# A change to a kernel

A Trainium2 kernel in Tile. Each change is traced through the code before it is run; then its result is given, and at the end why.

## The inputs

From the reference program:

~~~python
D_MODEL = 1024
BATCH = 1
SEQ = 1024
DEPTH = 1
HEAD_DIM = 64
N_Q_HEADS = 8
N_KV_HEADS = 2
Q_REP = N_Q_HEADS // N_KV_HEADS
ATTN_WIDTH = N_Q_HEADS * HEAD_DIM
KV_WIDTH = N_KV_HEADS * HEAD_DIM
WINDOW = 128
ATTN_BLOCK = 128
N_GMLP_GROUPS = 8
GMLP_WIDTH = D_MODEL - ATTN_WIDTH
GMLP_GROUP_DIM = GMLP_WIDTH // N_GMLP_GROUPS
CHUNK = 128
MIX_WIDTH = ATTN_WIDTH + GMLP_WIDTH
IN_WIDTH = ATTN_WIDTH + 2 * KV_WIDTH + 2 * GMLP_WIDTH
N_EXPERTS = 32
TOP_K = 4
D_FF = D_MODEL
SWIGLU_LIMIT = 7.0
SWIGLU_ALPHA = 1.702
MOE_BLOCK = 128
LN_EPS = 1e-5
DEEPNORM_ALPHA = (2.0 * DEPTH) ** 0.25
DEEPNORM_BETA = (8.0 * DEPTH) ** -0.25
NEG_INF = -1e30
kernel_name = "hybrid_swa_sink_gmlp_moe_deepnorm"
~~~

The reference program's inputs, by name, type and shape:

~~~text
x: float32 [1, 1024, 1024]
w_in: float32 [1, 1024, 1792]
b_in: float32 [1, 1792]
sinks: float32 [1, 8]
ln_v_g: float32 [1, 512]
ln_v_b: float32 [1, 512]
w_spatial: float32 [1, 8, 128, 128]
b_spatial: float32 [1, 8, 128]
w_out: float32 [1, 1024, 1024]
b_out: float32 [1, 1024]
ln1_g: float32 [1, 1024]
ln1_b: float32 [1, 1024]
w_router: float32 [1, 1024, 32]
b_router: float32 [1, 32]
w_gate: float32 [1, 32, 1024, 1024]
b_gate: float32 [1, 32, 1024]
w_up: float32 [1, 32, 1024, 1024]
b_up: float32 [1, 32, 1024]
w_down: float32 [1, 32, 1024, 1024]
b_down: float32 [1, 32, 1024]
ln2_g: float32 [1, 1024]
ln2_b: float32 [1, 1024]
~~~

## The kernel

This version passes the check below. Parts that the changes do not touch are left out, as marked.

~~~python
import math
from contextlib import ExitStack
import concourse.bass as bass
import concourse.tile as tile
from concourse import mybir
from concourse._compat import with_exitstack
F32 = mybir.dt.float32
F32R = mybir.dt.float32r
F16 = mybir.dt.float16
I32 = mybir.dt.int32
AF = mybir.ActivationFunctionType
OP = mybir.AluOpType
AX = mybir.AxisListType
PSUM = bass.MemoryType.PSUM
DRAM = bass.MemoryType.DRAM
S, D, NB = 1024, 1024, 8
ALPHA = 2.0 ** 0.25
EPS = 1e-5
NEG = -1e30
SENT = -3.0e38
BIG = 3.0e38
NE = 32
LIMIT = 7.0
HS, WS, ZS = 2.0 ** 4, 2.0 ** 10, 2.0 ** 8
G2S = 2.0 ** 11
CAP = [256, 244, 216, 204, 192, 186, 180, 172, 164, 160, 154, 150, 148, 144, 140, 136,
       132, 130, 126, 124, 120, 118, 114, 110, 106, 104, 102, 98, 96, 92, 88, 80]
ORDER = [r for i in range(NE // 2) for r in (i, NE - 1 - i)]
CAP = [CAP[r] for r in ORDER]
NFL = NE * 12
class Layer:
    def __init__(self, tc, ctx, a):
        self.tc, self.nc, self.a = tc, tc.nc, a
        self.base = ctx.enter_context(tc.tile_pool(name="base", bufs=1))
        self.dram = ctx.enter_context(tc.tile_pool(name="dram", bufs=1, space=DRAM))
    def consts(self):
        nc, p, a = self.nc, self.base, self.a
        self.iden = p.tile([128, 128], F32, name="iden")
        ones = p.tile([128, 128], F32, name="ones")
        nc.gpsimd.memset(ones, 1.0)
        nc.gpsimd.affine_select(self.iden, ones, pattern=[[-1, 128]], compare_op=OP.is_equal, fill=0.0,
                                base=0, channel_multiplier=1)
        self.amask = p.tile([128, 2, 128], F32, name="amask")
        nc.gpsimd.memset(self.amask, 0.0)
        nc.gpsimd.affine_select(self.amask[:, 0], self.amask[:, 0], pattern=[[1, 128]], compare_op=OP.is_gt,
                                fill=NEG, base=0, channel_multiplier=-1)
        nc.gpsimd.affine_select(self.amask[:, 1], self.amask[:, 1], pattern=[[-1, 128]], compare_op=OP.is_ge,
                                fill=NEG, base=0, channel_multiplier=1)
        self.i4 = p.tile([128, 32], F32, name="i4")
        nc.gpsimd.tensor_copy(self.i4, self.iden[:, 0:32])
        for g in range(1, 4):
            nc.gpsimd.tensor_add(self.i4, self.i4, self.iden[:, 32 * g:32 * g + 32])
        self.mhalf = p.tile([128, 8], F32, name="mhalf")
        nc.gpsimd.memset(self.mhalf, -0.5)
        self.iden16 = p.tile([128, 128], F16, name="iden16")
        nc.gpsimd.tensor_copy(self.iden16, self.iden)
        self.ones16 = p.tile([128, 128], F16, name="ones16")
        nc.gpsimd.memset(self.ones16, 1.0)
        self.below = p.tile([128, 128], F16, name="below")
        nc.gpsimd.affine_select(self.below, self.ones16, pattern=[[1, 128]], compare_op=OP.is_gt, fill=0.0,
                                base=0, channel_multiplier=-1)
        self.iota1 = p.tile([128, 256], F16, name="iota1")
        nc.gpsimd.iota(self.iota1, pattern=[[1, 256]], base=1, channel_multiplier=0,
                       allow_small_or_imprecise_dtypes=True)
        self.dummy = p.tile([128, 2], F32, name="dummy")
        nc.gpsimd.iota(self.dummy[:, 0:1], pattern=[[1, 1]], base=S, channel_multiplier=1,
                       allow_small_or_imprecise_dtypes=True)
        nc.gpsimd.tensor_scalar(self.dummy[:, 1:2], self.dummy[:, 0:1], -1.0, None, op0=OP.mult)
        self.tri = p.tile([96, 32], F32, name="tri")
        self.ibd = p.tile([96, 96], F32, name="ibd")
        nc.sync.dma_start(self.ibd, a["slots"])
        for g in range(3):
            gs = slice(32 * g, 32 * g + 32)
            nc.gpsimd.affine_select(self.tri[gs], ones[gs, 0:32], pattern=[[-1, 32]], compare_op=OP.is_gt,
                                    fill=0.0, base=0, channel_multiplier=1)
        self.ecol = p.tile([32, 1], F16, name="ecol")
        nc.gpsimd.iota(self.ecol, pattern=[[1, 1]], base=0, channel_multiplier=1,
                       allow_small_or_imprecise_dtypes=True)
        self.LG = p.tile([128, NB, 36], F32, name="LG")
        nc.gpsimd.memset(self.LG, SENT)
        self.T8 = p.tile([128, NB, 8], F32, name="T8")
        nc.gpsimd.memset(self.T8, SENT)
        self.M = p.tile([128, NB, NE], F16, name="M")
        self.cum = p.tile([128, NB + 1, NE], F16, name="cum")
        nc.gpsimd.memset(self.cum[:, 0], 0.0)
        self.TS = p.tile([96, NB, 128], F16, name="TS")
        self.FH = p.tile([128, NB], F32, name="FH")
        self.htab = self.dram.tile([S + 128, 2 * D], F16, name="htab")
        self.h32 = self.dram.tile([S + 128, D], F32, name="h32")
        self.acc = self.dram.tile([S + 128, D], F32, name="acc")
    def load_consts_a(self):
        nc, p, a = self.nc, self.keep, self.a
        self.bT = p.tile([128, 9], F32, name="bT")
        nc.gpsimd.dma_start(self.bT, a["b_t"])
        self.sink = p.tile([128, 8], F32, name="sink")
        nc.gpsimd.dma_start(self.sink, a["sink"].to_broadcast([128, 8]))
    def row(self, pool, name, n, eng=None):
        t = pool.tile([128, n], F32, name=name)
        (eng or self.nc.gpsimd).dma_start(t, self.a[name].to_broadcast([128, n]))
        return t
    def phase_a(self):
        tc, nc, a = self.tc, self.nc, self.a
        p = self.keep
        pa = self.pa
        ps = self.psa
        self.q = p.tile([128, 4, S], F32, name="q")
        self.kbd = p.tile([128, 2, S], F32, name="kbd")
        self.v = p.tile([128, NB, 128], F32, name="v")
        self.u = p.tile([128, 4, S], F32, name="u")
        self.g = p.tile([128, NB, 512], F32, name="g")
        nc.gpsimd.memset(self.kbd[0:64, 1], 0.0)
        nc.gpsimd.memset(self.kbd[64:128, 0], 0.0)
        zero = pa.tile([128, S], F32, name="zero")
        nc.gpsimd.memset(zero, 0.0)
        nc.gpsimd.dma_start(self.htab[S:], zero.bitcast(F16))
        nc.gpsimd.dma_start(self.h32[S:], zero)
        nc.gpsimd.dma_start(self.acc[S:], zero)
        xh, xl = {}, {}
        def load_x(h):
            xr = pa.tile([128, 8, 512], F32, name="raw", bufs=1)
            for k in range(0, 8, 2):
                nc.sync.dma_start(xr[:, k:k + 2], a["x_t"][h, :, k:k + 2])
            return xr
        def split_x(h, xr, k):
            t = pa.tile([128, 512], F32R, name="xh", bufs=10)
            nc.scalar.activation(t, xr[:, k], AF.Copy)
            xh[h, k] = t
            l = pa.tile([128, 512], F32R, name="xl", bufs=10)
            nc.vector.tensor_sub(l, xr[:, k], t.bitcast(F32))
            xl[h, k] = l
        def load_w(pc):
            kind, c0, n = pc
            if kind == "T":
                w = pa.tile([128, 8, 128 * n], F32, name="rw", bufs=2)
                for i in range(n):
                    nc.sync.dma_start(w[:, :, 128 * i:128 * i + 128], a["w_t"][c0 + i])
            else:
                w = pa.tile([128, 8, 320], F32, name="rw", bufs=2)
                nc.sync.dma_start(w, a["w_m"][c0])
            return w
        def split_w(pc, w):
            n = w.shape[2]
            wh = pa.tile([128, 8, n], F32R, name="wh", bufs=2)
            wl = pa.tile([128, 8, n], F32R, name="wl", bufs=2)
            for k in range(0, 8, 4):
                nc.scalar.activation(wh[:, k:k + 4], w[:, k:k + 4], AF.Copy)
                nc.vector.tensor_sub(wl[:, k:k + 4], w[:, k:k + 4], wh[:, k:k + 4].bitcast(F32))
            return wh, wl
        PIECES = [("T", 0, 2), ("T", 2, 2), ("T", 4, 1), ("M", 0, 0), ("M", 1, 0), ("T", 5, 2), ("T", 7, 2)]
        seq = [(h, pc) for h in range(2) for pc in PIECES]
        self.bvg = self.row(pa, "b_vg", 640)
        self.lvg = self.row(pa, "ln_vg", 512)
        self.lvb = self.row(pa, "ln_vb", 512)
        raw = {0: load_w(PIECES[0])}
        xr = {0: load_x(0)}
        raw[1] = load_w(PIECES[1])
        W = {0: split_w(PIECES[0], raw[0])}
        for k in range(8):
            split_x(0, xr[0], k)
        def t_chunk(h, pc, i, wh, wl):
            c = pc[1] + i
            pt = ps.tile([128, 512], F32, name="pt", bufs=4)
            cs = slice(128 * i, 128 * i + 128)
# ... lines 164 to 176 left out
        def m_block(h, pc, t, wh, wl):
            b = 4 * h + t
            pm = ps.tile([128, 512], F32, name="pt", bufs=4)
            ts = slice(128 * t, 128 * t + 128)
            for k in range(8):
                nc.tensor.matmul(pm[:, :320], xh[h, k][:, ts], wh[:, k], start=(k == 0), stop=False)
                nc.tensor.matmul(pm[:, :320], xl[h, k][:, ts], wh[:, k], start=False, stop=False)
                nc.tensor.matmul(pm[:, :320], xh[h, k][:, ts], wl[:, k], start=False, stop=(k == 7))
            if pc[1] == 0:
                nc.vector.tensor_add(self.v[:, b], pm[:, :128], self.bvg[:, :128])
                nc.vector.tensor_add(self.g[:, b, :192], pm[:, 128:320], self.bvg[:, 128:320])
            else:
                nc.vector.tensor_add(self.g[:, b, 192:], pm[:, :320], self.bvg[:, 320:])
                nc.scalar.activation(self.g[:, b], self.g[:, b], AF.Gelu_apprx_tanh)
                self.ln_v(b)
        for i, (h, pc) in enumerate(seq):
            if i + 1 < len(seq):
                if i + 1 == len(PIECES):
                    split_x(1, xr[1], 0)
                    split_x(1, xr[1], 1)
                W[i + 1] = split_w(seq[i + 1][1], raw.pop(i + 1))
            if i + 2 < len(seq):
                raw[i + 2] = load_w(seq[i + 2][1])
            if i == 1:
                xr[1] = load_x(1)
            wh, wl = W.pop(i)
            if pc[0] == "T":
                for j in range(pc[2]):
                    t_chunk(h, pc, j, wh, wl)
            else:
                for t in range(4):
                    m_block(h, pc, t, wh, wl)
            if i + 1 == len(PIECES):
                for k in range(2, 8):
                    split_x(1, xr[1], k)
    def ln_v(self, b):
        nc, pa = self.nc, self.pa
        g = self.g[:, b].rearrange("p (a d) -> p a d", d=64)
        st = pa.tile([128, 4, 8], F32, name="lnst", bufs=2)
        sq = pa.tile([128, 8, 64], F32, name="lnsq", bufs=2)
        def bc(x):
            return x[:, :, None].to_broadcast([128, 8, 64])
# ... lines 219 to 228 left out
    def phase_b(self):
        tc, nc, a = self.tc, self.nc, self.a
        pb, ps = self.pb, self.psb
        woh = pb.tile([128, 8, D], F32R, name="woh")
        wol = pb.tile([128, 8, D], F32R, name="wol")
        wsT = pb.tile([128, 8, 128], F32, name="wsT")
# ... lines 235 to 238 left out
        bs = pb.tile([128, 4, 128], F32, name="bs")
# ... lines 240 to 244 left out
        wr = pb.tile([128, 8, 32], F32, name="wr")
        nc.gpsimd.dma_start(wr, a["w_r"])
        def wo_piece(n):
            w = pb.tile([128, 8, 128], F32, name="t4k", bufs=3)
            nc.sync.dma_start(w, a["w_o"][n])
            return w
        def wo_split(n, w):
            cs = slice(128 * n, 128 * n + 128)
            nc.scalar.activation(woh[:, :, cs], w, AF.Copy)
            nc.vector.tensor_sub(wol[:, :, cs], w, woh[:, :, cs].bitcast(F32))
        P, ST, MX, XB, H = {}, {}, {}, {}, {}
        def load_xb(b):
            x = pb.tile([128, D], F32, name="xb", bufs=2)
            nc.sync.dma_start(x, a["x"][b])
            nc.scalar.mul(x, x, ALPHA)
            nc.gpsimd.tensor_add(x, x, bout)
            XB[b] = x
        PT, PO, PG, MH, HT, PL, TK = {}, {}, {}, {}, {}, {}, {}
        def scores(b):
# ... lines 264 to 267 left out
            s = P[b] = pb.tile([128, 4, 2, 256], F32, name="s", bufs=1)
            st = ST[b] = pb.tile([128, 5, 8], F32, name="st", bufs=2)
            for c in range(4):
                pp = ps.tile([128, 2, 256], F32, name="psc", bufs=2)
# ... lines 272 to 284 left out
        def weigh(b):
            nk = 256 if b else 128
            s, st = P[b], ST.pop(b)
            nc.vector.tensor_add(st[:, 4], st[:, 3], st[:, 2])
            nc.vector.reciprocal(st[:, 4], st[:, 4])
            for i in range(8):
                nc.vector.tensor_scalar(s[:, i // 2, i % 2, :nk], s[:, i // 2, i % 2, :nk], st[:, 4, i:i + 1], None,
                                        op0=OP.mult)
        def blocks(b):
            return [(0, b - 1), (1, b)] if b else [(0, b)]
        def turn(b):
            s = P.pop(b)
            for i, kb in blocks(b):
                for z in range(2):
                    pp = ps.tile([128, 4, 128], F32, name="pst", bufs=2)
                    for c in range(4):
                        nc.tensor.transpose(pp[:, c], s[:, c, z, 128 * i:128 * i + 128], self.iden)
                    t = PT[b, i, z] = pb.tile([128, 4, 128], F32, name="pT", bufs=4)
                    nc.scalar.copy(t, pp)
        def attend(b):
            mh, ml = MX[b]
            po = ps.tile([128, 4, 128], F32, name="pso", bufs=2)
            n = len(blocks(b))
            for i, kb in blocks(b):
                for z in range(2):
                    nc.tensor.matmul(po[64 * z:64 * z + 64], self.v[:, kb, 64 * z:64 * z + 64], PT.pop((b, i, z)),
                                     start=(i == 0), stop=(i == n - 1))
            nc.scalar.copy(mh[:, 0:4], po)
            nc.vector.tensor_sub(ml[:, 0:4], po, mh[:, 0:4].bitcast(F32))
        def gate(b):
            mh = pb.tile([128, 8, 128], F32R, name="mh", bufs=2)
            ml = pb.tile([128, 8, 128], F32R, name="ml", bufs=2)
            MX[b] = mh, ml
            pg = ps.tile([128, 4, 128], F32, name="pso", bufs=2)
# ... lines 319 to 323 left out
            sg = pb.tile([128, 4, 128], F32, name="sg", bufs=1)
# ... lines 325 to 328 left out
        def out_mm(b, n):
            mh, ml = MX[b]
            cs = slice(512 * n, 512 * n + 512)
            po = PO[b, n] = ps.tile([128, 512], F32, name="psp", bufs=2)
            for k in range(8):
                nc.tensor.matmul(po, mh[:, k], woh[:, k, cs], start=(k == 0), stop=False)
                nc.tensor.matmul(po, ml[:, k], woh[:, k, cs], start=False, stop=False)
                nc.tensor.matmul(po, mh[:, k], wol[:, k, cs], start=False, stop=(k == 7))
        def out_add(b, n):
            x = XB[b]
            cs = slice(512 * n, 512 * n + 512)
            nc.vector.tensor_add(x[:, cs], PO.pop((b, n)), x[:, cs])
            if n == 0:
                HT[b] = pb.tile([128, 2, 6], F32, name="bn", bufs=2), pb.tile([128, 4], F32, name="mv", bufs=2)
            nc.vector.bn_stats(HT[b][0][:, n], x[:, cs])
            if n:
                self.scale1(*HT[b])
        def norm1(b):
            x = XB[b]
            st, mv = HT.pop(b)
            self.scale2(mv)
            nc.scalar.activation(x, x, AF.Identity, scale=mv[:, 2:3], bias=mv[:, 3:4])
            nc.gpsimd.tensor_mul(x, x, l1g)
        def norm2(b):
            h = XB[b]
            nc.vector.tensor_add(h, h, l1b)
            hi = pb.tile([128, 2, D], F16, name="t4k", bufs=3)
# ... lines 356 to 361 left out
            ha = pb.tile([128, D], F32, name="t4k", bufs=3)
            nc.gpsimd.tensor_scalar(ha, h, ALPHA, None, op0=OP.mult)
            nc.sync.dma_start(self.acc[rows], ha)
        def route1(b):
            h = XB.pop(b)
            hT = H[b] = pb.tile([128, 8, 128], F32, name="t4k", bufs=3)
            for n in range(2):
                pp = ps.tile([128, 4, 128], F32, name="pst", bufs=2)
                for c in range(4):
                    k = 4 * n + c
                    nc.tensor.transpose(pp[:, c], h[:, 128 * k:128 * k + 128], self.iden)
                nc.scalar.copy(hT[:, 4 * n:4 * n + 4], pp)
        def route2(b):
            hT = H.pop(b)
            pl = ps.tile([128, 512], F32, name="psc", bufs=2)
            for k in range(8):
                gs = slice(32 * (k % 4), 32 * (k % 4) + 32)
                nc.tensor.matmul(pl[gs, :128], wr[:, k], hT[:, k], start=(k < 4), stop=(k >= 4),
                                 tile_position=(0, 32 * (k % 4)))
            lp = PL[b] = pb.tile([128, 128], F32, name="lp", bufs=1)
            nc.vector.tensor_copy(lp, pl[:, :128])
        def route3(b):
            p2 = ps.tile([128, 512], F32, name="psc", bufs=2)
# ... lines 385 to 387 left out
            t8 = pb.tile([128, 8], F32, name="t8", bufs=2)
            nc.vector.max(t8, lg)
            gt = pb.tile([128, 44], F32, name="gt", bufs=1)
# ... lines 391 to 394 left out
            mr = pb.tile([128, 36], F32, name="mr", bufs=2)
# ... lines 396 to 400 left out
        def route4(b):
            gt, mk = TK.pop(b), self.M[:, b]
            p3 = ps.tile([128, 512], F32, name="psc", bufs=2)
            nc.tensor.matmul(p3[:, :32], self.below, mk, start=True, stop=False)
            nc.tensor.matmul(p3[:, :32], self.ones16, self.cum[:, b], start=False, stop=True)
            nc.vector.reciprocal(gt[:, 34:35], gt[:, 33:34])
            nc.vector.scalar_tensor_tensor(gt[:, 0:32], gt[:, 0:32], gt[:, 34:35], mk, op0=OP.mult, op1=OP.mult)
            sk = TK[b] = pb.tile([128, 96], F16, name="sk", bufs=2)
            nc.vector.tensor_copy(sk[:, 32:64], gt[:, 0:32])
            nc.vector.tensor_sub(gt[:, 0:32], gt[:, 0:32], sk[:, 32:64])
            nc.vector.tensor_scalar(sk[:, 64:96], gt[:, 0:32], G2S, None, op0=OP.mult)
            nc.vector.scalar_tensor_tensor(sk[:, 0:32], p3[:, :32], 1.0, mk, op0=OP.add, op1=OP.mult)
        def route5(b):
            p4 = ps.tile([128, 1024], F16, name="psc", bufs=2)
            nc.tensor.transpose(p4[:96, :128], TK.pop(b), self.iden16)
            nc.vector.tensor_copy(self.TS[:, b], p4[:96, :128])
        w = [wo_piece(0), wo_piece(1)]
        load_xb(0)
        scores(0)
        for n in range(8):
            wo_split(n, w[n])
            if n + 2 < 8:
                w.append(wo_piece(n + 2))
        weigh(0)
        gate(0)
        turn(0)
        attend(0)
        load_xb(1)
        for b in range(NB + 2):
            def do(f, blk, *x):
                if 0 <= blk < NB:
                    f(blk, *x)
            do(scores, b + 1)
            do(norm1, b - 1)
            do(route2, b - 2)
            do(out_mm, b, 0)
            do(weigh, b + 1)
            do(out_add, b, 0)
            do(route3, b - 2)
            do(gate, b + 1)
            do(norm2, b - 1)
            do(out_mm, b, 1)
            do(turn, b + 1)
            do(route4, b - 2)
            do(out_add, b, 1)
            do(route1, b - 1)
            do(attend, b + 1)
            do(route5, b - 2)
            if b:
                do(load_xb, b + 1)
    def rank(self):
        nc, p, ps = self.nc, self.pm, self.psr
        self.V = p.tile([128, NB, NE, 4], F16, name="V")
        nc.gpsimd.memset(self.V[:, :, :, 1:2], 1.0)
        nc.gpsimd.iota(self.V[:, :, :, 0:1], pattern=[[128, NB], [0, NE], [0, 1]], base=0, channel_multiplier=1,
                       allow_small_or_imprecise_dtypes=True)
        self.PP = p.tile([128, NB, NE], F16, name="PP")
        w = p.tile([96, 8], F32, name="rkw")
        row = p.tile([128, NE], F32, name="crow")
        tot = p.tile([128, 3, NE], F16, name="tot")
        nc.vector.tensor_copy(tot, self.cum[:, NB:NB + 1].to_broadcast([128, 3, NE]))
        pr = ps.tile([128, 512], F32, name="pr", bufs=2)
        nc.tensor.matmul(pr[:, :NE], self.ones16, tot[:, 0], start=True, stop=True)
        nc.tensor.matmul(pr[:96, 64:65], tot.rearrange("p a e -> p (a e)"), self.ones16[:, 0:1], start=True, stop=True)
        nc.vector.tensor_copy(row, pr[:, :NE])
        nc.vector.tensor_copy(w[:, 0:1], pr[:96, 64:65])
        eq = p.tile([96, NE], F32, name="eq")
        nc.vector.scalar_tensor_tensor(eq, row[:96], w[:, 0:1], self.tri, op0=OP.is_equal, op1=OP.mult)
        nc.vector.scalar_tensor_tensor(eq, row[:96], w[:, 0:1], eq, op0=OP.is_gt, op1=OP.add,
                                       accum_out=w[:, 1:2])
        perm = p.tile([96, 96], F16, name="perm")
        nc.vector.tensor_scalar(perm, self.ibd, w[:, 1:2], None, op0=OP.is_equal)
        cnt = p.tile([32, 1], F16, name="cnt")
        nc.vector.tensor_copy(cnt, w[:32, 0:1])
        pe = ps.tile([128, 512], F32, name="pr", bufs=2)
        nc.tensor.matmul(pe[0:1, 0:32], self.ecol, perm[0:32, 0:32], start=True, stop=True)
        nc.tensor.matmul(pe[0:1, 32:64], cnt, perm[0:32, 0:32], start=True, stop=True)
        self.slot_e = p.tile([1, NE], I32, name="slot_e")
        nc.vector.tensor_copy(self.slot_e, pe[0:1, 0:32])
        self.slot_c = p.tile([1, NE], F32, name="slot_c")
        nc.vector.tensor_copy(self.slot_c, pe[0:1, 32:64])
        for g in range(2):
            pv = ps.tile([128, 4, 128], F32, name="pv", bufs=2)
            for i in range(4):
                nc.tensor.matmul(pv[:, i, :96], self.TS[:, 4 * g + i], perm, start=True, stop=True)
            nc.vector.tensor_copy(self.PP[:, 4 * g:4 * g + 4], pv[:, :, 0:32])
            for i in range(2):
                nc.vector.tensor_copy(self.V[:, 4 * g:4 * g + 4, :, 2 + i], pv[:, :, 32 + 32 * i:64 + 32 * i])
    def moe(self):
        tc, nc, a, pm, ps = self.tc, self.nc, self.a, self.pw, self.psm
        E, BI, IDX, GW, XG, XT, HID, YT = {}, {}, {}, {}, {}, {}, {}, {}
        def subs(j):
            n = CAP[j]
            return [(0, min(n, 128))] + ([(128, n - 128)] if n > 128 else [])
        def onehot(j):
            n = CAP[j]
            oh = OH[j] = pm.tile([128, NB, n], F16, name="oh", bufs=1)
            nc.vector.tensor_tensor(oh, self.iota1[:, None, :n].to_broadcast([128, NB, n]),
                                    self.PP[:, :, j:j + 1].to_broadcast([128, NB, n]), op=OP.is_equal)
        def rows_of(j):
            oh = OH.pop(j)
            pt = ps.tile([128, 512], F32, name="pt", bufs=2)
            for i, (o, m) in enumerate(subs(j)):
                p4 = PT[j, o] = pt[:, 4 * i:4 * i + 4]
                for b in range(NB):
                    nc.tensor.matmul(p4[:m], oh[:, b, o:o + m], self.V[:, b, j], start=(b == 0), stop=(b == NB - 1))
        def index(j):
            for o, m in subs(j):
                t = pm.tile([128, 4], F32, name="ixf", bufs=4)
                nc.vector.tensor_copy(t[:m], PT.pop((j, o))[:m])
                ix = IDX[j, o] = pm.tile([128, 1], I32, name="ix", bufs=10)
                nc.vector.scalar_tensor_tensor(t[:m, 0:1], t[:m, 1:2], self.dummy[:m, 1:2], t[:m, 0:1],
                                               op0=OP.mult, op1=OP.add)
                nc.vector.tensor_scalar(ix[:m], t[:m, 0:1], self.dummy[:m, 0:1], None, op0=OP.add)
                gw = GW[j, o] = pm.tile([128, 1], F32, name="gw", bufs=10)
                nc.vector.scalar_tensor_tensor(gw[:m], t[:m, 3:4], 1.0 / G2S, t[:m, 2:3], op0=OP.mult, op1=OP.add)
        def gather(j):
            for o, m in subs(j):
                x = XG[j, o] = pm.tile([128, 2 * D], F16, name="xg", bufs=4)
                nc.gpsimd.indirect_dma_start(out=x[:m], out_offset=None, in_=self.htab,
                                             in_offset=bass.IndirectOffsetOnAxis(ap=IDX[j, o][:m], axis=0))
        XP = {}
        def xpose(j, o, m):
            if o == 0:
                XT[j] = pm.tile([128, 2, 8, CAP[j]], F16, name="xt", bufs=2)
            x = XG.pop((j, o))
            for z in range(2):
                pt = XP[j, o, z] = ps.tile([128, 8, 128], F16, name="pt", bufs=2)
                for k in range(8):
                    nc.tensor.transpose(pt[:, k, :m], x[:m, z * D + 128 * k:z * D + 128 * k + 128],
                                        self.iden16[:m, :m])
        def xcopy(j, o, m):
            for z in range(2):
                nc.scalar.copy(XT[j][:, z, :, o:o + m], XP.pop((j, o, z))[:, :, :m])
        pieces, at = [], {}
        for s in range(NE + 1):
            if s == NE:
                pieces += [(None, 0, 0)] * 2
            for hf in range(2):
                for kind, j in (("g", s), ("u", s), ("d", s - 1)):
                    if 0 <= j < NE:
                        at[kind, j, hf] = len(pieces)
                        pieces.append((kind, j, hf))
        RAW, W, OH, PT, PG = {}, {}, {}, {}, {}
        nfl = [0]
        self.FL = self.pm.tile([128, NFL], F32, name="FL")
        def load(i):
            if not 0 <= i < len(pieces):
                return
            kind, j, hf = pieces[i]
            if kind is None:
                return
            if j not in E:
                E[j] = nc.sync.value_load(self.slot_e[0:1, j:j + 1], min_val=0, max_val=NE - 1)
                BI[j] = pm.tile([128, 24], F32, name="bi", bufs=3)
                nc.sync.dma_start(BI[j], a["b_e"][bass.ds(E[j], 1)].rearrange("o p c -> p (o c)"))
            src = a["w_" + kind][bass.ds(E[j], 1), hf].rearrange("o p k c -> p (o k) c")
            for z in range(2):
                w = RAW[i, z] = pm.tile([128, 4, 512], F32, name="raw", bufs=6)
                nc.sync.dma_start(w, src[:, 4 * z:4 * z + 4])
        def hi(i, z):
            if z == 0:
                W[i] = pm.tile([128, 2, 8, 512], F16, name="wsp", bufs=4)
            nc.scalar.activation(W[i][:, 0, 4 * z:4 * z + 4], RAW[i, z], AF.Copy, scale=WS)
        def lo(i, z):
            t = W[i][:, :, 4 * z:4 * z + 4]
            nc.vector.scalar_tensor_tensor(t[:, 1], RAW.pop((i, z)), WS, t[:, 0], op0=OP.mult, op1=OP.subtract,
                                           accum_out=self.FL[:, nfl[0]:nfl[0] + 1])
            nfl[0] += 1
        def mm(out, w, x, fc):
            n = 0
            for k in range(8):
                for wz, xz in ((0, 0), (0, 1), (1, 0)):
                    nc.tensor.matmul(out, w[:, wz, k, 128 * fc:128 * fc + 128], x[:, xz, k], start=(n == 0), stop=(n == 23))
                    n += 1
        def bc(t, c0, nf, n):
            return t[:, c0:c0 + nf, None].to_broadcast([128, nf, n])
        def groups(j):
            nf = 4 if CAP[j] <= 128 else 2
            return [(f, nf) for f in range(0, 4, nf)]
        def multiply(i):
            kind, j, hf = pieces[i]
            n = CAP[j]
            w = W.pop(i)
            x = (HID if kind == "d" else XT)[j]
            for f, nf in groups(j):
                pt = ps.tile([128, 512], F32, name="p" + kind, bufs=2)
                pt = PG[kind, j, hf, f] = pt[:, :nf * n].rearrange("p (f n) -> p f n", n=n)
                for q in range(nf):
                    mm(pt[:, q], w, x, f + q)
        GV, UV = {}, {}
        def glu1(j, hf, f, nf):
            n = CAP[j]
            c = 4 * hf + f
            if c == 0:
                HID[j] = pm.tile([128, 2, 8, n], F16, name="hid", bufs=2)
            pg, pu = PG.pop(("g", j, hf, f)), PG.pop(("u", j, hf, f))
            def tmp(nm):
                return pm.tile([128, 512], F32, name=nm, bufs=2)[:, :nf * n].rearrange("p (f n) -> p f n", n=n)
            gv, uv = GV[j, c], UV[j, c] = tmp("gv"), tmp("uv")
            nc.vector.scalar_tensor_tensor(gv, pg, 1.0 / (HS * WS), bc(BI[j], c, nf, n), op0=OP.mult, op1=OP.add)
            nc.vector.tensor_scalar(gv, gv, LIMIT, None, op0=OP.min)
            nc.vector.scalar_tensor_tensor(uv, pu, 1.0 / (HS * WS), bc(BI[j], 8 + c, nf, n), op0=OP.mult, op1=OP.add)
            nc.vector.tensor_scalar(uv, uv, LIMIT, -LIMIT, op0=OP.min, op1=OP.max)
        def glu2(j, c):
            nc.scalar.activation(GV[j, c], GV[j, c], AF.Gelu_apprx_sigmoid)
        def glu3(j, c):
            nc.vector.scalar_tensor_tensor(UV[j, c], UV[j, c], 1.0, GV[j, c], op0=OP.add, op1=OP.mult)
        def glu4(j, c, nf):
            nc.scalar.activation(HID[j][:, 0, c:c + nf], UV[j, c], AF.Copy, scale=ZS)
        def glu5(j, c, nf):
            h = HID[j][:, :, c:c + nf]
            nc.vector.scalar_tensor_tensor(h[:, 1], UV[j, c], ZS, h[:, 0], op0=OP.mult, op1=OP.subtract)
        def down(j, hf, f, nf):
            n = CAP[j]
            c = 4 * hf + f
            if c == 0:
                YT[j] = pm.tile([128, 8, n], F32, name="yt", bufs=1)
            nc.vector.scalar_tensor_tensor(YT[j][:, c:c + nf], PG.pop(("d", j, hf, f)), 1.0 / (ZS * WS),
                                           bc(BI[j], 16 + c, nf, n), op0=OP.mult, op1=OP.add)
        YP = {}
        def turn(j, o, m):
            for g in range(2):
                pt = YP[j, o, g] = ps.tile([128, 4, 128], F32, name="pt", bufs=2)
                for i in range(4):
                    nc.tensor.transpose(pt[:m, i], YT[j][:, 4 * g + i, o:o + m], self.iden)
        def combine(j, o, m):
            y = pm.tile([128, D], F32, name="y", bufs=2)
            for g in range(2):
                nc.scalar.activation(y[:m, 512 * g:512 * g + 512], YP.pop((j, o, g))[:m].rearrange("p a b -> p (a b)"),
                                     AF.Copy, scale=GW[j, o][:m])
            nc.gpsimd.indirect_dma_start(out=self.acc, out_offset=bass.IndirectOffsetOnAxis(ap=IDX[j, o][:m], axis=0),
                                         in_=y[:m], in_offset=None, compute_op=OP.add)
        LA, LD = 2, 4
        n = len(pieces)
        ev = {}
        for j in range(NE):
            t = at["g", j, 0]
            for k, (f, d) in enumerate(((onehot, 11), (rows_of, 10), (index, 9), (gather, 8))):
                ev.setdefault((max(t - d, -6 + k), f.__name__), []).append((f, (j,)))
            for q, (o, m) in enumerate(subs(j)):
                for f in (xpose, xcopy):
                    ev.setdefault((max(t - 3 + q, -2 + q), f.__name__), []).append((f, (j, o, m)))
                for f in (turn, combine):
                    ev.setdefault((at["d", j, 1] + 2 + q, f.__name__), []).append((f, (j, o, m)))
        def run(i, *names):
            for nm in names:
                for f, x in ev.pop((i, nm), []):
                    f(*x)
        for i in range(LD):
            load(i)
        for i in range(-6, n + 4):
            run(i, "index", "turn", "xpose")
            kind, j, hf = pieces[i - 1] if 0 < i <= n else (None, 0, 0)
            gr = groups(j)
            sp = [(i + LA, z) for z in range(2)] if 0 <= i + LA < n and pieces[i + LA][0] else []
            if kind == "u":
                for f, nf in gr:
                    glu1(j, hf, f, nf)
            if kind == "d":
                for f, nf in gr:
                    down(j, hf, f, nf)
            for x in sp:
                hi(*x)
            if kind == "u":
                for f, nf in gr:
                    glu2(j, 4 * hf + f)
            for x in sp[:1]:
                lo(*x)
            if kind == "u":
                for f, nf in gr:
                    glu3(j, 4 * hf + f)
                    glu4(j, 4 * hf + f, nf)
            for x in sp[1:]:
                lo(*x)
            if kind == "u":
                for f, nf in gr:
                    glu5(j, 4 * hf + f, nf)
            run(i, "combine", "xcopy", "onehot", "gather")
            if 0 <= i < n and pieces[i][0]:
                multiply(i)
            run(i, "rows_of")
            if i >= 0:
                load(i + LD)
        assert not ev
    def rescue(self):
        tc, nc, a, pm = self.tc, self.nc, self.a, self.pm
        with tc.tile_pool(name="psq", bufs=1, space=PSUM) as ps:
            bad = pm.tile([128, NFL + NB], F32, name="bad")
            nc.vector.tensor_scalar(bad[:, :NFL], self.FL, 0.0, 0.0, op0=OP.mult, op1=OP.not_equal)
            nc.vector.tensor_scalar(bad[:, NFL:], self.FH, 0.0, 0.0, op0=OP.mult, op1=OP.not_equal)
            bs = pm.tile([128, 1], F32, name="bads")
            nc.vector.tensor_reduce(bs, bad, axis=AX.X, op=OP.max)
            on = pm.tile([128, 128], F32, name="onesf")
            nc.vector.memset(on, 1.0)
            pt = ps.tile([128, 512], F32, name="pa", bufs=1)
            nc.tensor.matmul(pt[:, 0:1], on, bs, start=True, stop=True)
            ok = pm.tile([128, 1], F32, name="okf")
            nc.vector.tensor_scalar(ok, pt[:, 0:1], 0.5, None, op0=OP.is_lt)
            first = pm.tile([128, NE], F32, name="first")
            for j in range(NE):
                nc.vector.memset(first[:, j:j + 1], float(CAP[j]))
            nc.vector.tensor_scalar(first, first, ok, None, op0=OP.mult)
            rest = pm.tile([1, NE], F32, name="rest")
            nc.vector.tensor_sub(rest, self.slot_c, first[0:1])
            flag = pm.tile([1, 4], I32, name="flag")
            most = pm.tile([1, 2], F32, name="most")
            nc.vector.tensor_reduce(most[:, 0:1], rest, axis=AX.X, op=OP.max)
            nc.vector.tensor_scalar(flag[:, 0:1], most[:, 0:1], 0.0, None, op0=OP.max)
            nc.vector.tensor_scalar(flag[:, 1:2], ok[0:1], -1.0, 1.0, op0=OP.mult, op1=OP.add)
            nblk = pm.tile([1, NE], I32, name="nblk")
            nb = pm.tile([1, NE], F32, name="nblkf")
            step = pm.tile([1, NE], F32, name="step")
            nc.vector.memset(nb, 0.0)
            for k in range(NB):
                nc.vector.tensor_scalar(step, rest, 128.0 * k, None, op0=OP.is_gt)
                nc.vector.tensor_add(nb, nb, step)
            nc.vector.tensor_copy(nblk, nb)
            some = nc.values_load(flag[0:1, 0:1], min_val=0, max_val=S)
            allr = nc.values_load(flag[0:1, 1:2], min_val=0, max_val=1)
        with tc.If(some > 0):
            with tc.tile_pool(name="rq", bufs=1) as p, tc.tile_pool(name="psq2", bufs=1, space=PSUM) as ps:
                with tc.If(allr > 0):
                    for b in range(NB):
                        x = p.tile([128, D], F32, name="x", bufs=2)
                        nc.sync.dma_start(x, self.h32[128 * b:128 * b + 128])
                        nc.vector.tensor_scalar(x, x, ALPHA, None, op0=OP.mult)
                        nc.sync.dma_start(self.acc[128 * b:128 * b + 128], x)
                with tc.For_i(0, NE, 1) as j:
                    vj = p.tile([128, NB, 4], F16, name="vj")
                    nc.vector.tensor_copy(vj, self.V[:, :, bass.ds(j, 1)].rearrange("p b o c -> p b (o c)"))
                    pj = p.tile([128, NB], F32, name="pj")
                    nc.vector.tensor_copy(pj, self.PP[:, :, bass.ds(j, 1)].rearrange("p b o -> p (b o)"))
                    at = p.tile([128, 1], F32, name="at")
                    nc.vector.tensor_copy(at, first[:, bass.ds(j, 1)])
                    e = nc.sync.value_load(self.slot_e[0:1, bass.ds(j, 1)], min_val=0, max_val=NE - 1)
                    bi = p.tile([128, 24], F32, name="bi")
                    nc.sync.dma_start(bi, a["b_e"][bass.ds(e, 1)].rearrange("o p c -> p (o c)"))
                    nk = nc.values_load(nblk[0:1, bass.ds(j, 1)], min_val=0, max_val=NB)
                    with tc.For_i(0, nk, 1):
                        self.block(p, ps, vj, pj, at, e, bi)
    def block(self, p, ps, vj, pj, at, e, bi):
        nc, a = self.nc, self.a
        io = p.tile([128, 128], F32, name="io")
        nc.vector.tensor_scalar(io, self.iota1[:, :128], at, None, op0=OP.add)
        nc.vector.tensor_scalar(at, at, 128.0, None, op0=OP.add)
        oh = p.tile([128, NB, 128], F16, name="oh")
        for b in range(NB):
            nc.vector.tensor_scalar(oh[:, b], io, pj[:, b:b + 1], None, op0=OP.is_equal)
        pt = ps.tile([128, 512], F32, name="pa", bufs=1)
        for b in range(NB):
            nc.tensor.matmul(pt[:, :4], oh[:, b], vj[:, b], start=(b == 0), stop=(b == NB - 1))
        t = p.tile([128, 4], F32, name="t")
        nc.vector.tensor_copy(t, pt[:, :4])
        ix = p.tile([128, 1], I32, name="ix")
        nc.vector.scalar_tensor_tensor(t[:, 0:1], t[:, 1:2], self.dummy[:, 1:2], t[:, 0:1], op0=OP.mult, op1=OP.add)
        nc.vector.tensor_scalar(ix, t[:, 0:1], self.dummy[:, 0:1], None, op0=OP.add)
        gw = p.tile([128, 1], F32, name="gw")
        nc.vector.scalar_tensor_tensor(gw, t[:, 3:4], 1.0 / G2S, t[:, 2:3], op0=OP.mult, op1=OP.add)
        x = p.tile([128, D], F32, name="xr")
        nc.gpsimd.indirect_dma_start(out=x, out_offset=None, in_=self.h32,
                                     in_offset=bass.IndirectOffsetOnAxis(ap=ix, axis=0))
        def turn(src, name):
            dst = p.tile([128, NB, 128], F32, name=name)
            for g in range(2):
                pp = ps.tile([128, 4, 128], F32, name="pb", bufs=2)
                for i in range(4):
                    nc.tensor.transpose(pp[:, i], src(4 * g + i), self.iden)
                nc.vector.tensor_copy(dst[:, 4 * g:4 * g + 4], pp)
            return dst
        def product(kind, hf, rhs, name):
            w = p.tile([128, 8, 512], F32, name="w", bufs=2)
            nc.sync.dma_start(w, a["w_" + kind][bass.ds(e, 1), hf].rearrange("o p k c -> p (o k) c"))
            pp = ps.tile([128, 4, 128], F32, name=name, bufs=1)
            for f in range(4):
                for k in range(8):
                    nc.tensor.matmul(pp[:, f], w[:, k, 128 * f:128 * f + 128], rhs[:, k], start=(k == 0), stop=(k == 7))
            return pp
        def bc(c):
            return bi[:, c:c + 4, None].to_broadcast([128, 4, 128])
        xT = turn(lambda i: x[:, 128 * i:128 * i + 128], "xT")
        hid = p.tile([128, 8, 128], F32, name="hd")
        for hf in range(2):
            pg = product("g", hf, xT, "pg")
            pu = product("u", hf, xT, "pu")
            gv = p.tile([128, 4, 128], F32, name="gv")
            uv = p.tile([128, 4, 128], F32, name="uv")
# ... lines 788 to 791 left out
            nc.vector.tensor_scalar(uv, uv, LIMIT, -LIMIT, op0=OP.min, op1=OP.max)
            nc.vector.scalar_tensor_tensor(hid[:, 4 * hf:4 * hf + 4], uv, 1.0, gv, op0=OP.add, op1=OP.mult)
        yt = p.tile([128, 8, 128], F32, name="yt")
        for hf in range(2):
            py = product("d", hf, hid, "pg")
            nc.vector.tensor_add(yt[:, 4 * hf:4 * hf + 4], py, bc(16 + 4 * hf))
        y = turn(lambda i: yt[:, i], "yr")
        nc.vector.tensor_scalar(y, y, gw, None, op0=OP.mult)
        nc.gpsimd.indirect_dma_start(out=self.acc, out_offset=bass.IndirectOffsetOnAxis(ap=ix, axis=0),
                                     in_=y.rearrange("p a b -> p (a b)"), in_offset=None, compute_op=OP.add)
    def final(self):
        nc, a, p = self.nc, self.a, self.pf
        l2g = self.row(p, "ln2_g", D)
        l2b = self.row(p, "ln2_b", D)
        for b in range(NB):
            x = p.tile([128, D], F32, name="x", bufs=4)
            nc.sync.dma_start(x, self.acc[128 * b:128 * b + 128])
            self.norm(p, x, l2g, l2b)
            nc.scalar.dma_start(a["out"][128 * b:128 * b + 128], x)
    def scale1(self, st, mv):
        nc = self.nc
        nc.vector.bn_aggr(mv[:, 0:2], st)
        nc.vector.tensor_scalar(mv[:, 1:2], mv[:, 1:2], EPS, None, op0=OP.add)
        nc.gpsimd.tensor_tensor(mv[:, 2:3], mv[:, 1:2], self.mhalf[:, 0:1], op=OP.pow)
    def scale2(self, mv):
        self.nc.vector.tensor_scalar(mv[:, 3:4], mv[:, 0:1], mv[:, 2:3], -1.0, op0=OP.mult, op1=OP.mult)
    def norm(self, p, x, g, b):
        nc = self.nc
        st = p.tile([128, 2, 6], F32, name="bn", bufs=2)
        for n in range(2):
            nc.vector.bn_stats(st[:, n], x[:, 512 * n:512 * n + 512])
        mv = p.tile([128, 4], F32, name="mv", bufs=2)
        self.scale1(st, mv)
        self.scale2(mv)
        nc.scalar.activation(x, x, AF.Identity, scale=mv[:, 2:3], bias=mv[:, 3:4])
        nc.gpsimd.tensor_mul(x, x, g)
        nc.vector.tensor_add(x, x, b)
    def run(self):
        tc = self.tc
        with tc.manual_schedule():
            self.consts()
            with tc.tile_pool(name="keep", bufs=1) as self.keep:
                self.load_consts_a()
                with tc.tile_pool(name="pa", bufs=1) as self.pa, tc.tile_pool(name="psa", bufs=1, space=PSUM) as self.psa:
                    self.phase_a()
                with tc.tile_pool(name="pb", bufs=1) as self.pb, tc.tile_pool(name="psb", bufs=1, space=PSUM) as self.psb:
                    self.phase_b()
            with tc.tile_pool(name="pm", bufs=1) as self.pm:
                with tc.tile_pool(name="psr", bufs=1, space=PSUM) as self.psr:
                    self.rank()
                with tc.tile_pool(name="pw", bufs=1) as self.pw, tc.tile_pool(name="psm", bufs=1, space=PSUM) as self.psm:
                    self.moe()
                self.rescue()
            with tc.tile_pool(name="pf", bufs=1) as self.pf:
                self.final()
@with_exitstack
def hybrid_layer(ctx, tc, a):
    Layer(tc, ctx, a).run()
# ... lines 850 to 877 left out
    slots = np.full((3, 32, 3, NE), -1.0, np.float32)
# ... lines 879 to 883 left out
def kernel(**inputs):
    import numpy as np
    import concourse.bacc as bacc
    from concourse.bass_utils import run_bass_kernel_spmd
    arrays = lay(**{k: np.asarray(v) for k, v in inputs.items()})
    nc = bacc.Bacc("TRN2", target_bir_lowering=False, num_devices=1)
    aps = {n: nc.dram_tensor(n, x.shape, mybir.dt.from_np(x.dtype), kind="ExternalInput").ap() for n, x in arrays.items()}
    aps["out"] = nc.dram_tensor("out", (S, D), F32, kind="ExternalOutput").ap()
    with tile.TileContext(nc) as tc:
        hybrid_layer(tc, aps)
    r = run_bass_kernel_spmd(nc, [arrays], core_ids=[0])
    return r.results[0]["out"].reshape(1, S, D)
~~~

## The check

Each version is built for the chip and then run in the instruction-level simulator with its race detector on. The run must end, and the outputs must be finite and agree with the reference within bounds. A version can fail by a data race, a semaphore race, a deadlock, NaN or inf, wrong values, a read of memory that it has not written, or a refusal by the build. The simulator fills memory that was never written with NaN and refuses most reads of bytes that still belong to an earlier tile. Tile gives a tile its slot at its first write; tiles of one tag take their slots in the order in which the code first writes them, while other ready work may be reordered; a deadlock over slots is found when the kernel is built.

## Change 1, to the kernel above

~~~diff
--- before.py
+++ after.py
@@ -25,6 +25,7 @@
 G2S = 2.0 ** 11
 CAP = [256, 244, 216, 204, 192, 186, 180, 172, 164, 160, 154, 150, 148, 144, 140, 136,
        132, 130, 126, 124, 120, 118, 114, 110, 106, 104, 102, 98, 96, 92, 88, 80]
+XB, WB, RB, GB, LALD = 2, 3, 6, 4, (2, 4)
 ORDER = [r for i in range(NE // 2) for r in (i, NE - 1 - i)]
 CAP = [CAP[r] for r in ORDER]
 NFL = NE * 12
@@ -508,21 +509,21 @@
             for o, m in subs(j):
                 t = pm.tile([128, 4], F32, name="ixf", bufs=4)
                 nc.vector.tensor_copy(t[:m], PT.pop((j, o))[:m])
-                ix = IDX[j, o] = pm.tile([128, 1], I32, name="ix", bufs=10)
+                ix = IDX[j, o] = pm.tile([128, 1], I32, name="ix", bufs=16)
                 nc.vector.scalar_tensor_tensor(t[:m, 0:1], t[:m, 1:2], self.dummy[:m, 1:2], t[:m, 0:1],
                                                op0=OP.mult, op1=OP.add)
                 nc.vector.tensor_scalar(ix[:m], t[:m, 0:1], self.dummy[:m, 0:1], None, op0=OP.add)
-                gw = GW[j, o] = pm.tile([128, 1], F32, name="gw", bufs=10)
+                gw = GW[j, o] = pm.tile([128, 1], F32, name="gw", bufs=16)
                 nc.vector.scalar_tensor_tensor(gw[:m], t[:m, 3:4], 1.0 / G2S, t[:m, 2:3], op0=OP.mult, op1=OP.add)
         def gather(j):
             for o, m in subs(j):
-                x = XG[j, o] = pm.tile([128, 2 * D], F16, name="xg", bufs=4)
+                x = XG[j, o] = pm.tile([128, 2 * D], F16, name="xg", bufs=GB)
                 nc.gpsimd.indirect_dma_start(out=x[:m], out_offset=None, in_=self.htab,
                                              in_offset=bass.IndirectOffsetOnAxis(ap=IDX[j, o][:m], axis=0))
         XP = {}
         def xpose(j, o, m):
             if o == 0:
-                XT[j] = pm.tile([128, 2, 8, CAP[j]], F16, name="xt", bufs=2)
+                XT[j] = pm.tile([128, 2, 8, CAP[j]], F16, name=f"xt{j % 2}", bufs=XB)
             x = XG.pop((j, o))
             for z in range(2):
                 pt = XP[j, o, z] = ps.tile([128, 8, 128], F16, name="pt", bufs=2)
@@ -533,14 +534,17 @@
             for z in range(2):
                 nc.scalar.copy(XT[j][:, z, :, o:o + m], XP.pop((j, o, z))[:, :, :m])
         pieces, at = [], {}
-        for s in range(NE + 1):
+        for s in range(0, NE + 2, 2):
             if s == NE:
-                pieces += [(None, 0, 0)] * 2
-            for hf in range(2):
-                for kind, j in (("g", s), ("u", s), ("d", s - 1)):
-                    if 0 <= j < NE:
-                        at[kind, j, hf] = len(pieces)
-                        pieces.append((kind, j, hf))
+                pieces.append((None, 0, 0))
+            prev = [("d", s - 2, 0), ("d", s - 2, 1), ("d", s - 1, 0), ("d", s - 1, 1)]
+            for t, (j, hf) in enumerate(((s, 0), (s + 1, 0), (s, 1), (s + 1, 1))):
+                if s == NE and t == 2:
+                    pieces.append((None, 0, 0))
+                for pc in (("g", j, hf), ("u", j, hf), prev[t]):
+                    if 0 <= pc[1] < NE:
+                        at[pc] = len(pieces)
+                        pieces.append(pc)
         RAW, W, OH, PT, PG = {}, {}, {}, {}, {}
         nfl = [0]
         self.FL = self.pm.tile([128, NFL], F32, name="FL")
@@ -552,15 +556,15 @@
                 return
             if j not in E:
                 E[j] = nc.sync.value_load(self.slot_e[0:1, j:j + 1], min_val=0, max_val=NE - 1)
-                BI[j] = pm.tile([128, 24], F32, name="bi", bufs=3)
+                BI[j] = pm.tile([128, 24], F32, name="bi", bufs=6)
                 nc.sync.dma_start(BI[j], a["b_e"][bass.ds(E[j], 1)].rearrange("o p c -> p (o c)"))
             src = a["w_" + kind][bass.ds(E[j], 1), hf].rearrange("o p k c -> p (o k) c")
             for z in range(2):
-                w = RAW[i, z] = pm.tile([128, 4, 512], F32, name="raw", bufs=6)
+                w = RAW[i, z] = pm.tile([128, 4, 512], F32, name="raw", bufs=RB)
                 nc.sync.dma_start(w, src[:, 4 * z:4 * z + 4])
         def hi(i, z):
             if z == 0:
-                W[i] = pm.tile([128, 2, 8, 512], F16, name="wsp", bufs=4)
+                W[i] = pm.tile([128, 2, 8, 512], F16, name="wsp", bufs=WB)
             nc.scalar.activation(W[i][:, 0, 4 * z:4 * z + 4], RAW[i, z], AF.Copy, scale=WS)
         def lo(i, z):
             t = W[i][:, :, 4 * z:4 * z + 4]
@@ -593,7 +597,7 @@
             n = CAP[j]
             c = 4 * hf + f
             if c == 0:
-                HID[j] = pm.tile([128, 2, 8, n], F16, name="hid", bufs=2)
+                HID[j] = pm.tile([128, 2, 8, n], F16, name=f"hid{j % 2}", bufs=2)
             pg, pu = PG.pop(("g", j, hf, f)), PG.pop(("u", j, hf, f))
             def tmp(nm):
                 return pm.tile([128, 512], F32, name=nm, bufs=2)[:, :nf * n].rearrange("p (f n) -> p f n", n=n)
@@ -631,7 +635,7 @@
                                      AF.Copy, scale=GW[j, o][:m])
             nc.gpsimd.indirect_dma_start(out=self.acc, out_offset=bass.IndirectOffsetOnAxis(ap=IDX[j, o][:m], axis=0),
                                          in_=y[:m], in_offset=None, compute_op=OP.add)
-        LA, LD = 2, 4
+        LA, LD = LALD
         n = len(pieces)
         ev = {}
         for j in range(NE):
~~~

### Trace

1. The diff, in order.
   - `XB, WB, RB, GB, LALD = 2, 3, 6, 4, (2, 4)`: new module names.
   - `ix`, `gw`: 10 to 16 slots. `xg`: `GB` = 4, unchanged.
   - `xt` becomes `xt0`/`xt1`, 2 slots each.
   - `pieces`/`at`: experts are now walked in pairs, with one empty piece before d(30,0) and one before d(31,0).
   - `bi`: 3 to 6 slots. `raw`: `RB` = 6, unchanged. `wsp`: 4 to 3 slots.
   - `hid` becomes `hid0`/`hid1`, 2 slots each.
   - `LA, LD = LALD`: still 2, 4.

2. Names. `phase_b` binds its own `XB` dict through `P, ST, MX, XB, H = ...`, which is local there. `moe` binds none of `XB`, `WB`, `RB`, `GB`, so `xpose` and the others read the module integers.

3. Piece list by hand.
   - s=0 gives g0h0, u0h0, g1h0, u1h0, g0h1, u0h1, g1h1, u1h1 at 0..7, since the d entries fail `0 <= pc[1] < NE`.
   - s=2 has base B=8: g(2,0) +0, u(2,0) +1, d(0,0) +2, g(3,0) +3, u(3,0) +4, d(0,1) +5, g(2,1) +6, u(2,1) +7, d(1,0) +8, g(3,1) +9, u(3,1) +10, d(1,1) +11.
   - Every later block has the same twelve entries.
   - s=32: None, d(30,0), d(30,1), None, d(31,0), d(31,1).

   There are 192 real pieces, so `nfl` reaches 384 = `NFL`. Every `u` still directly follows its `g`, so `PG.pop(("g", j, hf, f))` finds its key.

4. Does `wsp` hold with three slots? At trip i, `hi` first writes W[i+2] while W[i] and W[i+1] are live. The third slot is that of piece i-1, whose `multiply(i-1)` was written in the previous trip. ACT waits for that PE work, which needs W[i-1], written earlier. Middle trip i=10: W[12] takes W[9]'s slot. The empty pieces only shorten the set. No circle.

5. `raw`: trip i ends with `load(i + LD)`. Piece i+4 takes the slots of piece i+1, consumed by `lo` in trip i-1. At the start, four loads want eight tiles of six. Piece 3 waits for `lo(0)` at trip -2, and `lo(0)` needs only its own DMA and `hi(0)`.

6. `xt`. XT[s] is first written by `xcopy` at B-3. XT[s-2] is last read by u(s-2,1) at B-5, for s=2 at B-3. XT[s+1] is written at B+0, and XT[s-1] is last read at B-2. Two slots per parity cover the need. The even maximum is 256 columns and the odd maximum is 132 (CAP[31]).

7. `hid`. HID[s] starts in `glu1` at B+2, while HID[s-2] is read until d(s-2,1) at B+5: two live. HID[s+1] starts at B+5 while HID[s-1] lives until B+11: two live. Is HID complete before `d`? u(s-2,1) sits at B-5, its `glu5` comes at B-4, and d(s-2,0) is at B+2. In the first block u(1,1) is piece 7, finished at trip 8, and d(1,0) is piece 16. In the last, u(31,1) is finished one trip before the first empty piece, and d(31,0) comes later.

8. `yt` has one slot. `down(s-2)` runs at B+3 and B+6, `turn(s-2)` at B+7 and B+8, and `down(s-1)` first writes at B+9. `turn(s-1)` is at B+13 and, when above 128 rows, B+14; the next `down` is at B+15. At the tail, with B the base of s=32: `turn(29,128)` is at B+2, in the same trip as the first `down(30)`. `turn(30,128)` is at B+5 with the first `down(31)`. In both, `run(i, "index", "turn", "xpose")` stands above `down`, so the old YT is read first. The last turn is at B+8, and n = B+6, so `range(-6, n + 4)` reaches B+9. `assert not ev` holds.

9. `pt` has two slots and is the tightest tag. Expert 1 now has t=2, so `xpose(1,0)` falls at trip -1, as does `xpose(0,128)`. Both run before any `xcopy` of that trip, so four tiles are asked of two slots. Is that a deadlock?
   - In order: rows(0) 1, rows(1) 2, xpose(0,0) 3-4, rows(2) 5, xpose(0,128) 6-7, xpose(1,0) 8-9.
   - Tile 7 needs 5, read by `index(2)` first in that trip.
   - Tile 8 needs 6, released by `xcopy(0,128)` on ACT. Ahead of that copy ACT has `hi(1, z)`, needing `raw` and a free `wsp` slot, with no PE work behind `xpose(1,0)`.
   - Tile 9 needs 7, released by the same pair of copies.

   PE waits and ACT proceeds. The wait crosses engines, and the later reader is ready work that may go ahead.

10. The same tag in later trips. Modulo 12, `xpose` is at 9, 10, 0, and also 1 for experts 29 and 31; `turn` of the experts up to 29 is at 7, 8, 1, and also 2 for expert 29. At base(28)+1, `turn(25,0)` and `xpose(29,128)` meet; at base(30)+1, `turn(27,0)` and `xpose(31,128)` meet. The `xpose` tiles wait for `combine`, an ACT read of the `turn` tiles. Ahead of it ACT has only `hi(i+2)`, which needs `multiply(i-1)`, already earlier on PE. `combine` needs a `y` slot, released by an earlier scatter that waits on no later PE work. This also drains.

11. `oh` has one slot. `onehot(0)` and `onehot(1)` are both at -6, and both `rows_of` at -5. The second `onehot` on DVE waits for `rows_of(0)` on PE, which needs only the first. With the old list t was 4 for expert 1, and `max(4-11, -6)` also gave -6, so this meeting is not new. Afterwards `onehot` is at 1 and 4 and `rows_of` at 2 and 5.

12. Gathers and indices. `xg`: gathers at +4 and +7, transposes at +9, +10, +12, +13, so at most four live. `ix`/`gw` live about 31 trips, up to three pairs of at most four tiles: 12 of 16. `bi`: at the load of s+3, experts s-1 to s+3 are live, five of six.

13. PSUM is still `pt`, `pg`, `pu`, `pd`, two banks each: 8. `pg` and `pu` are read by `glu1` in the trip after `u`, written above `multiply`; `pd` likewise by `down`.

14. SBUF per partition, small tiles rounded to 32 B.
    - base 8640.
    - pm, with the rescue tiles, 7904.
    - pw: oh 4096, ixf 128, ix 512, gw 512, xg 16384, xt 16384+8448, bi 576, raw 49152, wsp 49152, hid 16384+8448, gv+uv 8192, yt 8192, y 8192: 194752.

    The total is 211296 against 212992 (208 KiB; the Trainium skill's SBUF page puts usable space at about that). About 1.7 KB remains. The growth is near 1.2 KB.

15. Registers. Up to five `E[j]` values on SP now overlap instead of about two or three. The Trainium skill does not give a count of registers, and nothing printed exceeds one.

16. Scatter into `acc`. The accumulating DMAs still go out expert by expert on one tile, `self.acc`, with indices unique apart from padding rows, which go to S plus the partition. The skill's DMA page warns that accumulates on the same bytes need a wait; Tile tracks `acc` as before, and nothing in the diff removes that.

17. Weighing. No wrong index, early reuse or circular wait was found. The riskiest new access is `xpose(1,0)` claiming `pt` while `xpose(0,128)` still holds both slots; `nc.scalar.copy(XT[j][:, z, :, o:o + m], XP.pop((j, o, z))[:, :, :m])`, which waits on nothing behind it, closes it. Remaining doubts are the thin SBUF margin and the builder's treatment of that stall. The forecast is a pass.

Verdict before the run: it passes the check (chance of passing: 86 in 100).

### Result

The version passed the check.

## Why change 1 passed

A near version deadlocked:

~~~text
DeadlockException: Deadlock detected!
Tile ix_25259 (needed by I-25261, InstTensorScalarPtr from kernel.py::515) is waiting for a slot of tag 'ix' (without tag= or offset=, a tile's tag is its name) of pool 'pw' (bufs=10); all of that tag's slots are held by ix_21741, ix_21748, ix_22107, ix_23284, ix_23291, ix_23658, ix_23665, ix_24866, ix_24873, ix_25252.
Tile raw_25500 (needed by I-25501, InstDMACopy from kernel.py::560) is waiting for a slot of tag 'raw' (without tag= or offset=, a tile's tag is its name) of pool 'pw' (bufs=6); all of that tag's slots are held by raw_25101, raw_25103, raw_25246, raw_25248, raw_25369, raw_25371.
[cut]
~~~

From that version to this one:

~~~diff
--- before.py
+++ after.py
@@ -510,9 +510,9 @@
                 t = pm.tile([128, 4], F32, name="ixf", bufs=4)
                 nc.vector.tensor_copy(t[:m], PT.pop((j, o))[:m])
-                ix = IDX[j, o] = pm.tile([128, 1], I32, name="ix", bufs=10)
+                ix = IDX[j, o] = pm.tile([128, 1], I32, name="ix", bufs=16)
                 nc.vector.scalar_tensor_tensor(t[:m, 0:1], t[:m, 1:2], self.dummy[:m, 1:2], t[:m, 0:1],
                                                op0=OP.mult, op1=OP.add)
                 nc.vector.tensor_scalar(ix[:m], t[:m, 0:1], self.dummy[:m, 0:1], None, op0=OP.add)
-                gw = GW[j, o] = pm.tile([128, 1], F32, name="gw", bufs=10)
+                gw = GW[j, o] = pm.tile([128, 1], F32, name="gw", bufs=16)
                 nc.vector.scalar_tensor_tensor(gw[:m], t[:m, 3:4], 1.0 / G2S, t[:m, 2:3], op0=OP.mult, op1=OP.add)
         def gather(j):
@@ -536,6 +536,10 @@
         pieces, at = [], {}
         for s in range(0, NE + 2, 2):
+            if s == NE:
+                pieces.append((None, 0, 0))
             prev = [("d", s - 2, 0), ("d", s - 2, 1), ("d", s - 1, 0), ("d", s - 1, 1)]
             for t, (j, hf) in enumerate(((s, 0), (s + 1, 0), (s, 1), (s + 1, 1))):
+                if s == NE and t == 2:
+                    pieces.append((None, 0, 0))
                 for pc in (("g", j, hf), ("u", j, hf), prev[t]):
                     if 0 <= pc[1] < NE:
@@ -553,5 +557,5 @@
             if j not in E:
                 E[j] = nc.sync.value_load(self.slot_e[0:1, j:j + 1], min_val=0, max_val=NE - 1)
-                BI[j] = pm.tile([128, 24], F32, name="bi", bufs=5)
+                BI[j] = pm.tile([128, 24], F32, name="bi", bufs=6)
                 nc.sync.dma_start(BI[j], a["b_e"][bass.ds(E[j], 1)].rearrange("o p c -> p (o c)"))
             src = a["w_" + kind][bass.ds(E[j], 1), hf].rearrange("o p k c -> p (o k) c")
~~~

The tightest place is the `ix` tag near the end. Paired order keeps an index from `index(j)` until `combine` after `d(j,1)`. Even experts have two tiles. Odd ones have one, except 29 (130 rows) and 31 (132 rows). Usually at most nine tiles are live, but at `index(31)` experts 26 to 31 need 2+1+2+2+2+2 = 11. `bufs=16` covers this.

With `bufs=10` the message shows holders spaced 2, 1, 2, 2, 2, 1, with an eleventh tile waiting; likely experts 26 to 30 and the first tile of 31. `index(31)` falls at base(30)-6, and `run(i, "index", "turn", "xpose")` puts it on VectorE before that trip's `down(26, 1)`. The slot of expert 26 is freed only by `combine(26)`, which needs `turn(26)` and so that `down`. The wait closes on itself. `raw` is likely a consequence, since `lo` frees it on the same blocked VectorE.

The rule comes from the code's order and the message: under `tc.manual_schedule()`, a slot must not wait for a release that depends on later work of the waiting engine. `gw` has the same lifetime and also got 16.

On a chip. No chip run of this version is shown, and a pass in the simulator leaves that open.

The trace in hindsight. Step 12 decided it: it sets the lifetime of `ix`/`gw` against 16 slots. Its "12 of 16" is a safe bound; the recounted peak is 11, reached only at `index(31)`. Step 8 soundly closes the `yt` tail.

Step 15 is false in "Up to five `E[j]` values on SP now overlap": the last load of `d(s-1,1)` is at B+7, and s+3 is first read at B+11, so four overlap.

Step 17 names `pt` as the riskiest access, while the near run broke on `ix`.

The result settles for this build the doubts about the SBUF margin, the registers and the stall on `pt`. No step rested on left-out lines.

To carry over. When work is reordered so that a tile lives longer, count the live tiles of each tag at the worst trip, including late items whose size adds a second tile. Then check whether the release of the oldest slot depends on later work of the engine that waits.
